# A change to a kernel

A Trainium2 kernel in Tile. Each change is traced through the code before it is run; then its result is given, and at the end why.

## The inputs

From the reference program:

~~~python
D_MODEL = 1024
BATCH = 1
SEQ = 1024
DEPTH = 1
EPS = 1e-6
POOL_WINDOWS = (2, 4, 8, 16)
N_POOL_GROUPS = len(POOL_WINDOWS)
POOL_WIDTH = D_MODEL // 2
POOL_GC = POOL_WIDTH // N_POOL_GROUPS
HEAD_DIM = 64
N_Q_HEADS = (D_MODEL // 2) // HEAD_DIM
N_KV_HEADS = 2
GROUP = N_Q_HEADS // N_KV_HEADS
ATTN_WIDTH = N_Q_HEADS * HEAD_DIM
KV_WIDTH = N_KV_HEADS * HEAD_DIM
WINDOW = 128
BLOCK = 128
NEG_INF = -1e30
ROPE_THETA = 500000.0
ROT_DIM = HEAD_DIM // 4
N_BRANCHES = 2
GATE_WIDTH = N_BRANCHES * D_MODEL
IN_SPLITS = (POOL_WIDTH, POOL_WIDTH + ATTN_WIDTH, POOL_WIDTH + ATTN_WIDTH + KV_WIDTH,
             POOL_WIDTH + ATTN_WIDTH + 2 * KV_WIDTH)
IN_WIDTH = POOL_WIDTH + ATTN_WIDTH + 2 * KV_WIDTH + GATE_WIDTH
D_FF = 4 * D_MODEL
kernel_name = "hybrid_pool_swa_sink_gated_block"
_drawn_inputs = setup_inputs
def setup_inputs(seed: int = 0) -> dict:
    key = jax.random.key(seed)
    ks = jax.random.split(key, 16)
    nrm = jax.random.normal
    f32 = jnp.float32
    def gain(k):
        return 1.0 + 0.1 * nrm(k, (DEPTH, D_MODEL), f32)
    return {
        "x": nrm(ks[0], (BATCH, SEQ, D_MODEL), f32),
        "g_mix_pre": gain(ks[1]),
        "w_in": nrm(ks[2], (DEPTH, D_MODEL, IN_WIDTH), f32) * D_MODEL ** -0.5,
        "b_in": 0.02 * nrm(ks[3], (DEPTH, IN_WIDTH), f32),
        "w_pool": nrm(ks[4], (DEPTH, N_POOL_GROUPS, POOL_GC, POOL_GC), f32) * POOL_GC ** -0.5,
        "pool_scale": 1.0 + 0.1 * nrm(ks[5], (DEPTH, POOL_WIDTH), f32),
        "attn_sinks": 0.5 * nrm(ks[6], (DEPTH, N_Q_HEADS), f32),
        "w_branch_pool": nrm(ks[7], (DEPTH, POOL_WIDTH, D_MODEL), f32) * POOL_WIDTH ** -0.5,
        "w_branch_attn": nrm(ks[8], (DEPTH, ATTN_WIDTH, D_MODEL), f32) * ATTN_WIDTH ** -0.5,
        "w_out": nrm(ks[9], (DEPTH, D_MODEL, D_MODEL), f32) * D_MODEL ** -0.5,
        "g_mix_post": gain(ks[10]),
        "g_mlp_pre": gain(ks[11]),
        "w_up": nrm(ks[12], (DEPTH, D_MODEL, D_FF), f32) * D_MODEL ** -0.5,
        "w_down": nrm(ks[13], (DEPTH, D_FF, D_MODEL), f32) * D_FF ** -0.5,
        "g_mlp_post": gain(ks[14]),
    }
def setup_inputs(seed=0):
    import zlib
    import numpy as np
    out = dict(_drawn_inputs(seed))
    spreads = {}
    factors = {'b_in': 3.3, 'attn_sinks': 8.0}
    for name, (base, spread) in spreads.items():
        noise = np.random.default_rng([zlib.crc32(name.encode()), seed]).standard_normal(out[name].shape)
        drawn = base * np.exp(spread * noise) if base else spread * noise
        out[name] = __import__('jax').numpy.asarray(drawn.astype(out[name].dtype))
    for name, factor in factors.items():
        out[name] = (out[name] * factor).astype(out[name].dtype)
    return out
~~~

## The kernel

This version passes the check below. Parts that the changes do not touch are left out, as marked.

~~~python
import numpy as np
from contextlib import ExitStack
import concourse.bass as bass
import concourse.tile as tile
from concourse import mybir
from concourse._compat import with_exitstack
F32 = mybir.dt.float32
F32R = mybir.dt.float32r
AF = mybir.ActivationFunctionType
ALU = mybir.AluOpType
AX = mybir.AxisListType
P = 128
S = 1024
D = 1024
NT = S // P
NK = D // P
EPS = 1e-6
NEG = -1e30
WINDOWS = (2, 4, 8, 16)
NH = 8
HD = 64
ROT = 16
THETA = 500000.0
F = 4096
NF = F // P
HEAD_ORDER = (0, 4, 1, 5, 2, 6, 3, 7)
PASSES = ((0, 0), (0, 1), (1, 0))
C_ID = 0
C_MASK = C_ID + P
C_COS = C_MASK + 2 * P
C_SIN = C_COS + NT * 8
C_CNT = C_SIN + NT * 8
C_N = C_CNT + 16
V_G = 0
V_BU = V_G + 8
V_BG = V_BU + 4
V_PS = V_BG + 16
V_GM = V_PS + 4
V_N = V_GM + 8
@with_exitstack
def block_kernel(ctx: ExitStack, tc, xt, x, consts, vecs, sinks, b_qkv, g_post, g_mlp_post,
                 w_qkv, w_u, w_g, w_pool, w_bp, w_ba, w_o, w_up, w_dn, x1_dram, spill, y_dram, wbp_dram, f_dram, r_dram, out):
    nc = tc.nc
    act, dve, pool, pe = nc.scalar, nc.vector, nc.gpsimd, nc.tensor
    cp = ctx.enter_context(tc.tile_pool(name="cp", bufs=1))
    bcp = ctx.enter_context(tc.tile_pool(name="bcp", bufs=2))
    st = ctx.enter_context(tc.tile_pool(name="st", bufs=3))
    wp = ctx.enter_context(tc.tile_pool(name="wp", bufs=6))
    sp = ctx.enter_context(tc.tile_pool(name="sp", bufs=3))
    psa_pool = tc.tile_pool(name="psa", bufs=1, space=bass.MemoryType.PSUM)
    psum = {"pool": psa_pool.__enter__(), "bufs": {"sc": 1, "at": 3, "mm": 3}}
    z_dram, u_dram = (spill[i:j] for i, j in ((0, 16), (16, 20)))
    cnt = [0]
    def nm(s):
        cnt[0] += 1
        return f"{s}_{cnt[0]}"
    def stage(shape):
        return st.tile([P] + shape, F32, tag="st", name=nm("st"))
    def wslot(shape):
        return wp.tile([P] + shape, F32R, tag="wh", name=nm("wh"))
    yp_pool = tc.tile_pool(name="yy", bufs=4, side="right")
    yy = yp_pool.__enter__()
    ga_ = ctx.enter_context(tc.tile_pool(name="ga", bufs=6))
    ap_pool = tc.tile_pool(name="ap", bufs=1)
    ap_ = ap_pool.__enter__()
    def at(tag, bufs, shape, dt=F32):
        return ap_.tile([P] + shape, dt, tag=tag, name=nm(tag), bufs=bufs)
    def bank(tag, shape=None):
        return psum["pool"].tile([P] + (shape or [512]), F32, tag=tag, name=nm(tag), bufs=psum["bufs"][tag])
    def small(n=8, tag="sm"):
        return sp.tile([P, n], F32, tag=tag, name=nm(tag))
    def flat(t):
        return t.rearrange("p a b -> p (a b)")
    def f32(ap):
        return ap.bitcast(F32)
    def split(hi, lo, src, eng=dve, first=None):
        if first is None:
            act.copy(hi, src)
        else:
            first.tensor_copy(hi, src)
        eng.tensor_tensor(lo, src, f32(hi), ALU.subtract)
# ... lines 82 to 96 left out
    ROOT_D = D ** -0.5
# ... lines 98 to 114 left out
    cst = cp.tile([P, C_N], F32, name="cst")
    vec = cp.tile([P, V_N], F32, name="vec")
    ssq = cp.tile([P, NT], F32, name="ssq")
    ms1 = cp.tile([P, NT], F32, name="ms1")
    eps_y = cp.tile([P, NT], F32, name="eps_y")
    cp.tile([P, 40], F32, name="room")
    snk = cp.tile([P, NH], F32, name="snk")
    nsnk = cp.tile([P, NH], F32, name="nsnk")
    r1 = cp.tile([P, NT], F32, name="r1")
    eps = cp.tile([P, 1], F32, name="eps")
    dve.memset(eps, EPS)
    pad = sp.tile([P, 32], F32, name="pad", bufs=1)
    dve.memset(pad, NEG)
    ws_first = stage([768])
    nc.scalar.dma_start(ws_first[:, :512], w_qkv[0][:, :512])
    warm = small(1, "warm")
    act.activation(warm, eps, AF.Identity)
    ident = cst[:, C_ID:C_ID + P]
    from_prev = cst[:, C_MASK:C_MASK + P].bitcast(mybir.dt.uint32)
    own_t = cst[:, C_MASK + P:C_MASK + 2 * P]
    neg = pad[:, :1]
    def bcast(src, n):
        t = bcp.tile([P, 1024], F32, tag="bc", name=nm("bc"))
        nc.sync.dma_start(t[:, :n], src.unsqueeze(0).broadcast_to([P, n]))
        return t
    xpool = tc.tile_pool(name="xp", bufs=16, side="right", reuse_waits="tile")
    xp = xpool.__enter__()
    xs_ = []
    wq, wkv = [], []
    zeros = xp.tile([P, 2, 512], F32R, tag="x", name="zeros")
    dve.memset(f32(zeros[:, 0, :]), 0.0)
    def mm_q(n, k, bq):
        for j, (xh, h) in enumerate(PASSES):
            pe.matmul(bq, xs_[k][n // 4][:, xh, n % 4 * P:(n % 4 + 1) * P], wq[k][:, h, :],
                      start=k == 0 and j == 0, stop=k == NK - 1 and j == 2)
    def bkv_of(n):
        return bkv[n // 2 * 2][:, n % 2, :] if n < 4 else bkv[n][:, 0, :]
    def mm_kv(n, k, joint=False):
        for j, (xh, h) in enumerate(PASSES):
            pe.matmul(bkv_of(n), xs_[k][n // 4][:, xh, n % 4 * P:(n % 4 + 1) * P],
                      wkv[k // 2][:, h, k % 2, :], start=k == 0 and j == 0 and not (joint and n % 2),
                      stop=k == NK - 1 and j == 2 and not (joint and n % 2 == 0))
    bq01 = bank("sc", [2, 512])
    bq = {0: bq01[:, 0, :], 1: bq01[:, 1, :], 2: bank("mm"), 3: bank("mm")}
# ... lines 159 to 162 left out
    def token_square(n):
        t = at("s8", 3, [D])
        nc.sync.dma_start(t, x[n])
        act.activation(t, t, AF.Square, accum_out=ssq[:, n:n + 1])
    def cast_x(t, xs, gk, c, o):
        d = slice(c.start - o, c.stop - o)
        act.activation(t[:, 0, d], xs[:, c], AF.Identity, scale=gk)
        dve.scalar_tensor_tensor(t[:, 1, d], xs[:, c], gk, f32(t[:, 0, d]), ALU.mult, ALU.subtract)
    QUARTER, FIRST, SECOND = slice(0, 128), slice(0, 512), slice(512, 1024)
    REST = slice(128, 512)
    owed_x = []
    for k in range(NK):
        xs = at("s4", 4, [S])
        ws = stage([768]) if k else ws_first
        if k == 0:
            nc.sync.dma_start(vec, vecs)
# ... lines 179 to 187 left out
        if k < 2:
            owed_x.append((k, xs))
        elif k == 2:
            for k_, x_ in owed_x:
                nc.sync.dma_start(x_[:, SECOND], xt[k_][:, SECOND])
        halves_ = [xp.tile([P, 2, 512], F32R, tag="x", name=nm("x")) for _ in range(2)]
        gk = vec[:, V_G + k:V_G + k + 1]
        q = wslot([2, 512]) if k < 6 else ga_.tile([P, 2, 512], F32R, tag="ga", name=nm("wq"))
        if k % 2 == 0:
            wkv.append(ga_.tile([P, 2, 2, 256], F32R, tag="ga", name=nm("wkv")))
        kv = wkv[-1]
        xs_.append(halves_)
        if k == 0:
            split(q[:, 0, :], q[:, 1, :], ws[:, :512])
# ... lines 202 to 213 left out
        if k >= 2:
            token_square(k - 2)
        wq.append(q)
        for n in range(4):
            mm_q(n, k, bq[n])
# ... lines 219 to 231 left out
    def pre_qkv(n):
        tf = yy.tile([P, 1024], F32, tag="y", name=nm("y")) if n in (2, 3) else at("qkv", 3, [1024])
# ... lines 234 to 242 left out
        b = sp.tile([P, 10, 2, 8], F32, tag="rb", name=nm("rb"), bufs=1)
# ... lines 244 to 249 left out
    def split_v(src, tag, bufs):
        t = at(tag, bufs, [2, 2, HD], F32R)
        split(t[:, :, 0, :], t[:, :, 1, :], src, pool, pool)
        return t.rearrange("p a l d -> p a (l d)")
# ... lines 254 to 278 left out
    SCALE = HD ** -0.5
    def wide(ap):
        return ap.unsqueeze(1).unsqueeze(1).broadcast_to([P, 2, 2, P])
# ... lines 282 to 299 left out
    def score_prev(n, g):
        s4, other = prev.pop((n, g))
        dve.copy_predicated(s4, wide(from_prev), other)
    def softmax_max(n):
        s8 = scores[n].rearrange("p a b k -> p (a b) k")
        nmx, es, den = (sp.tile([P, NH], F32, tag=t, name=nm(t)) for t in ("nmx", "es", "den"))
        dve.tensor_reduce(nmx, s8, AX.X, ALU.max)
        dve.scalar_tensor_tensor(nmx, nmx, -SCALE, nsnk, ALU.mult, ALU.min)
        dve.tensor_tensor(es, snk, nmx, ALU.add)
        soft[n] = s8, nmx, es, den
    def softmax_exp(n, heads):
        s8, nmx, es, den = soft[n]
        if heads[0] == 0:
            act.activation(es, es, AF.Exp)
        for h in heads:
            act.activation(s8[:, h], s8[:, h], AF.Exp, scale=SCALE, bias=nmx[:, h:h + 1], accum_out=den[:, h:h + 1])
    def softmax_scale(n):
        s8, nmx, es, den = soft.pop(n)
        dve.tensor_tensor(den, den, es, ALU.add)
        dve.reciprocal(den, den)
        dve.tensor_tensor(s8, s8, den.unsqueeze(2).broadcast_to([P, NH, P]), ALU.mult)
    probs = {}
    def attend_t(n):
        s8 = scores.pop(n)
        pt = [at("s4", 4, [NH, P], F32R) for _ in range(2)]
        for kv in range(2):
            b = bank("at", [4, P])
            for m in range(4):
                pe.transpose(b[:, m], s8[:, kv, m], ident)
            split(*(t[:, 4 * kv:4 * kv + 4] for t in pt), b)
        probs[n] = pt, None
    def attend_own(n):
        if n:
            pt = probs[n][0]
            pc = [at("s4", 4, [NH, P], F32R) for _ in range(2)]
            for t, s in zip(pc, pt):
                dve.tensor_tensor(t, f32(s), own_t.unsqueeze(1).broadcast_to([P, NH, P]), ALU.mult)
            probs[n] = pt, pc
    def attend_v(n):
        pt, pc = probs.pop(n)
        yt = yy.tile([P, 2, 4, P], F32, tag="y", name=nm("yt"))
# ... lines 341 to 352 left out
    rb = bcp.tile([P, 1024], F32, tag="bc", name="rb_all")
    def make_rb():
        nc.sync.dma_start(r_dram.rearrange("n p -> p n"), r1)
        nc.sync.dma_start(rb, r_dram.rearrange("n p -> (n p)").unsqueeze(0).broadcast_to([P, S]))
    def load_w(src, shape):
        ws = stage(shape)
        nc.sync.dma_start(ws, src)
        hi, lo = wslot(shape), wslot(shape)
        split(hi, lo, ws)
        return hi, lo
    def mm_fm(bs, whi, wlo, rhs, nk):
        for k in range(nk):
            for th in range(2):
                for hl in range(2):
                    pe.matmul(bs[th], whi[:, k, :], rhs(k, hl, th), start=k == 0 and hl == 0, stop=False)
            for th in range(2):
                pe.matmul(bs[th], wlo[:, k, :], rhs(k, 0, th), start=False, stop=k == nk - 1)
    def xr(k, hl, th):
        return xs_[k][th][:, hl, :]
    OPERAND = {1: "B11", 2: "B21", 3: "B22", 4: "T4", 5: "T1", 6: "T2", 7: "T3"}
    class Pairs:
        def __init__(self, src, big, result, close_first, close0, close1):
            self.src, self.big, self.result = src, big, result
            self.close_first, self.close0, self.close1 = close_first, close0, close1
            self.X = {n: [None] * 4 for n in OPERAND.values()}
            self.raw, self.w, self.sums, self.f0, self.b1 = {}, {}, {}, {}, {}
        def sum_tile(self, p):
            return ga_.tile([P, 2, 4, P], F32, tag="ga", name=nm("ws"))
        def load(self, f, t=None):
            t = stage([NK, P]) if t is None else t
            nc.sync.dma_start(t, self.src[f])
            self.raw[f] = t
        def operand(self, p, i, place=None):
            r0, r1_ = self.raw[2 * p], self.raw.get(2 * p + 1)
            if i in (5, 6, 3):
                if p not in self.sums:
                    self.sums[p] = self.sum_tile(p)
                    dve.tensor_tensor(self.sums[p][:, 0], r1_[:, :4], r1_[:, 4:], ALU.add)
                src, s2 = self.sums[p][:, 0], self.sums[p][:, 1]
                if i == 6:
                    dve.tensor_tensor(s2, src, r0[:, :4], ALU.subtract)
                    src = s2
                elif i == 3:
                    src = r0[:, 4:]
                    dve.tensor_tensor(src, src, s2, ALU.subtract)
            elif i == 7:
                src = r0[:, :4]
                dve.tensor_tensor(src, r0[:, :4], r1_[:, :4], ALU.subtract)
            else:
                src = r0[:, :4] if i == 1 else r0[:, 4:] if i == 2 else r1_[:, 4:]
            if place is None:
                place = self.big if i in (5, 6, 7) and p else wslot
            t = place([2, 4, P])
            split(t[:, 0], t[:, 1], src)
            self.w[p, i] = t
        def prepare(self, p):
            self.load(2 * p)
            self.operand(p, 1)
            self.operand(p, 2)
        def mm(self, b, p, i, kts=range(4), after=False):
            w, xo = self.w[p, i], self.X[OPERAND[i]]
            for kt in kts:
                for j, (wh, xh) in enumerate(PASSES):
                    pe.matmul(b, w[:, wh, kt, :], xo[kt][:, xh, :], start=not after and kt == 0 and j == 0,
                              stop=kt == 3 and j == 2, skip_group_check=after)
        def m1(self, p, b, f=None):
            self.b1[p] = b
            self.mm(b, p, 1)
            self.f0[p] = self.result() if f is None else f
            act.copy(self.f0[p][:, 512:], b)
        def m2(self, p):
            b = self.b1.pop(p)
            self.mm(b, p, 2, after=True)
            self.close_first(self.f0[p][:, :512], b)
        def rest(self, p, f1, b6, b7, b5, done=(), then=None, b4=None):
            f0 = self.f0.pop(p)
            u2 = f0[:, 512:]
            if 6 not in done:
                self.mm(b6, p, 6)
            dve.tensor_tensor(u2, u2, b6, ALU.add)
            if p in self.b1:
                self.f0[p] = f0
                self.m2(p)
            if 7 not in done:
                self.mm(b7, p, 7)
            v7 = f1[:, 512:] if b4 is None else f1[:, :512]
            dve.tensor_tensor(v7, u2, b7, ALU.add)
            if then:
                then()
            self.mm(b5, p, 5)
            dve.tensor_tensor(f1[:, 512:], v7, b5, ALU.add)
            if b4 is None:
                self.mm(b7, p, 4, after=True)
                dve.tensor_tensor(f1[:, :512], u2, b7, ALU.add)
            else:
                self.mm(b4, p, 4)
                dve.tensor_tensor(v7, v7, b4, ALU.add)
            self.close1(2 * p + 1, f1)
            self.mm(b5, p, 3, after=True)
            dve.tensor_tensor(u2, u2, b5, ALU.add)
            self.close0(2 * p, f0)
    wu, wb = {}, {}
    late, todo = [], []
    def flush(todo):
        while todo:
            todo.pop(0)()
    def ar(shape):
        return ga_.tile([P] + shape, F32R, tag="ga", name=nm("ar"))
    def load_wb(gi):
        ws = flat(yy.tile([P, 2, 512], F32, tag="y", name=nm("wb")))
        nc.sync.dma_start(ws, w_bp[gi])
        def part(dj):
            if dj == 0:
                wb[gi] = wslot([D]), wslot([D])
            sl = slice(dj * 512, (dj + 1) * 512)
            hi, lo = (t[:, sl] for t in wb[gi])
            sc = vec[:, V_PS + gi:V_PS + gi + 1]
            act.activation(hi, ws[:, sl], AF.Identity, scale=sc)
            dve.scalar_tensor_tensor(lo, ws[:, sl], sc, f32(hi), ALU.mult, ALU.subtract)
        for dj in range(2):
            todo.append(lambda dj=dj: part(dj))
    def ripe():
        if todo and not held[0]:
            todo.pop(0)()
    def product(p, i):
# ... lines 478 to 486 left out
        if i == 1:
            gt.f0[p] = ga_.tile([P, S], F32, tag="ga", name=nm("f"))
# ... lines 489 to 493 left out
    def wb_half(gi, dj):
        if dj == 0:
            wt[gi] = ga_.tile([P, D], F32, tag="ga", name=nm("wt"))
# ... lines 497 to 506 left out
    wt, wpts, held = {}, [], [False]
    def x_tile(shape):
        return xp.tile([P] + shape, F32R, tag="x", name=nm("ws"))
    def others():
# ... lines 511 to 537 left out
        wpt = bcp.tile([P, 2, 4, P], F32R, tag="bc", name="wpt")
        wpts.append(wpt)
        todo.insert(0, lambda: split(wpt[:, 0], wpt[:, 1], wps))
        def ask(p):
            todo.append(lambda: gt.operand(p, 1, ar if p % 2 else wslot))
            todo.append(lambda: gt.operand(p, 2, x_tile if p < 6 else ar))
        gt.load(4)
        for p in range(8):
# ... lines 546 to 551 left out
            if p < 5:
                gt.load(2 * p + 6)
            if gi not in wb:
                flush(todo)
            yield from wb_half(gi, dj)
            yield from product(p, 2)
    def release():
        held[0] = False
        ripe()
    stream = others()
    owed = [0.0]
    def fill(t):
        owed[0] += t
        while owed[0] > 0:
            c = next(stream, None)
            if c is None:
                owed[0] = 0.0
                return
            owed[0] -= c
# ... lines 571 to 585 left out
    def y_place():
        return flat(yy.tile([P, 2, 512], F32, tag="y", name=nm("t")))
    def gate_close(m, f):
        act.activation(f, f, AF.Sigmoid, bias=vec[:, V_BG + m:V_BG + m + 1])
        nc.scalar.dma_start(z_dram[m], f)
    def gate_close0(m, f):
        gate_close1(m, f)
    def gate_close1(m, f):
        dve.tensor_tensor(f, f, rb, ALU.mult)
        gate_close(m, f)
    def gate_result():
        return flat(yy.tile([P, 2, 512], F32, tag="y", name=nm("z")))
    gt = Pairs([w_g[m] for m in range(16)] + [w_u[m] for m in range(4)], ar, gate_result, None, gate_close0, gate_close1)
    raw_x = {}
    def load_x(kt, place):
        for k in (kt, 4 + kt):
            t = place()
            nc.sync.dma_start(t, xt[k])
            raw_x.setdefault(kt, []).append(t)
    def build_gate(kt, place):
        ab = raw_x.pop(kt)
# ... lines 607 to 622 left out
    def u_sums(p):
        r0, r1_ = gt.raw[2 * p], gt.raw[2 * p + 1]
        t = gt.sums[p] = gt.sum_tile(p)
        dve.tensor_tensor(t[:, 0], r1_[:, :4], r1_[:, 4:], ALU.add)
        dve.tensor_tensor(t[:, 1], t[:, 0], r0[:, :4], ALU.subtract)
        dve.tensor_tensor(r0[:, :4], r0[:, :4], r1_[:, :4], ALU.subtract)
        dve.tensor_tensor(r0[:, 4:], r0[:, 4:], t[:, 1], ALU.subtract)
    def u_split(p, products, place):
        r0, r1_, t = gt.raw[2 * p], gt.raw[2 * p + 1], gt.sums[p]
        src = {6: t[:, 1], 7: r0[:, :4], 5: t[:, 0], 4: r1_[:, 4:], 3: r0[:, 4:]}
        for i in products:
            w = gt.w[p, i] = place([2, 4, P])
            split(w[:, 0], w[:, 1], src[i])
    LOW, HIGH = range(4), range(4, 8)
    with tc.manual_schedule(engines={mybir.EngineType.PE, mybir.EngineType.DVE, mybir.EngineType.Activation}):
# ... lines 638 to 668 left out
        for n in range(NT):
# ... lines 670 to 693 left out
            if n == 5:
                load_x(0, lambda: at("qkv", 3, [S]))
            elif n == 6:
                t0 = build_gate(0, lambda: xp.tile([P, 2, 512], F32R, tag="x", name=nm("T")))
                next(t0)
            elif n == 7:
                next(t0)
                gt.prepare(8)
                gt.load(17)
                load_x(1, y_place)
            held[0] = True
# ... lines 705 to 708 left out
        gt.load(19, ga_.tile([P, NK, P], F32, tag="ga", name=nm("wr")))
        fill(1e3)
        u_sums(8)
        u_split(8, (6, 7, 5), ar)
    ap_pool.__exit__(None, None, None)
    psa_pool.__exit__(None, None, None)
    psum["pool"] = ctx.enter_context(tc.tile_pool(name="ps", bufs=4, space=bass.MemoryType.PSUM,
                                                reuse_waits="tile"))
    psum["bufs"] = {"at": 4, "mm": 4}
    gp_pool = tc.tile_pool(name="gp", bufs=17, reuse_waits="tile")
    gp = gp_pool.__enter__()
    def g32(shape):
        return gp.tile([P] + shape, F32, tag="g", name=nm("g"))
    def gr(shape):
        return gp.tile([P] + shape, F32R, tag="g", name=nm("gr"))
    def u_close(p, f1, b6, b7, b5, b4):
        u2 = gt.f0[p][:, 512:]
        dve.tensor_tensor(u2, u2, b6, ALU.add)
        dve.tensor_tensor(f1[:, :512], u2, b7, ALU.add)
        dve.tensor_tensor(f1[:, 512:], f1[:, :512], b5, ALU.add)
        dve.tensor_tensor(f1[:, :512], f1[:, :512], b4, ALU.add)
        nc.scalar.dma_start(u_dram[2 * p - 15], f1)
    def u_last(p, b5):
        f0 = gt.f0.pop(p)
        dve.tensor_tensor(f0[:, 512:], f0[:, 512:], b5, ALU.add)
        nc.scalar.dma_start(u_dram[2 * p - 16], f0)
    def b32(shape):
        return bcp.tile([P] + shape, F32, tag="bc", name=nm("f"))
    with tc.manual_schedule(engines={mybir.EngineType.PE, mybir.EngineType.DVE, mybir.EngineType.Activation,
                                     mybir.EngineType.SP}):
        gt.m1(8, bank("mm"), b32([S]))
        load_x(2, lambda: g32([S]))
        u_sums(9)
        u_split(8, (4,), wslot)
        gt.m1(9, bank("mm"))
        u_split(9, (6, 7, 5), gr)
        u_split(9, (4,), wslot)
        for p in (8, 9):
            b = gt.b1.pop(p)
            gt.mm(b, p, 2, after=True)
            act.copy(gt.f0[p][:, :512], b)
        ub = {8: [bank("at") for _ in range(4)], 9: [bank("mm") for _ in range(4)]}
        def u_products(kt):
            for p in (8, 9):
                for i, b in zip((6, 7, 5, 4), ub[p]):
                    gt.mm(b, p, i, (kt,))
        u_products(0)
        for kt in (1, 2, 3):
            if kt == 1:
                load_x(3, y_place)
            for _ in build_gate(kt, lambda: gr([2, 512])):
                pass
            if kt == 1:
                for p in (8, 9):
                    u_split(p, (3,), wslot)
            elif kt == 2:
                gt.load(0)
                gt.load(1)
            u_products(kt)
        gt.operand(0, 6)
        uf = [gate_result() for _ in range(2)]
        u_close(8, uf[0], *ub[8])
        gt.f0[0] = gate_result()
        nc.sync.dma_start(gt.f0[0], z_dram[0])
        u_close(9, uf[1], *ub[9])
        gt.mm(ub[8][2], 8, 3, after=True)
        gt.operand(0, 7)
        gt.mm(ub[9][2], 9, 3, after=True)
        u_last(8, ub[8][2])
        gt.load(2)
        gt.load(3, g32([NK, P]))
        u_last(9, ub[9][2])
    asp = [[None, None], [None, None]]
    def load_attn():
        for kh in range(2):
            for th in range(2):
                ws = stage([2, 512])
                nc.sync.dma_start(ws, y_dram[th][:, 2 * kh:2 * kh + 2])
                hi = xp.tile([P, 2, 512], F32R, tag="x", name=nm("yahi"))
                lo = xp.tile([P, 2, 512], F32R, tag="x", name=nm("yalo"))
                split(hi, lo, ws)
                asp[th][kh] = (hi, lo)
    for p in range(8):
        if p + 1 < 8:
            gt.f0[p + 1] = gate_result()
            nc.sync.dma_start(gt.f0[p + 1], z_dram[2 * p + 2])
        if p > 1:
            gt.load(2 * p)
            gt.load(2 * p + 1, g32([NK, P]) if p > 2 else None)
        for i in (6, 7, 5, 4, 3) if p else (5, 4, 3):
            gt.operand(p, i)
        tag = "at" if p % 2 == 0 else "mm"
        gt.rest(p, gate_result(), bank(tag), bank(tag), bank(tag), then=load_attn if p == 7 else None,
                b4=None if p else bank("mm"))
    zg = {}
    def gate_pair(base, j):
        zg[base, j] = [g32([2, 512]) for _ in range(2)]
        for th, t in enumerate(zg[base, j]):
            nc.sync.dma_start(t, z_dram[base + 2 * j:base + 2 * j + 2, :, th * 512:(th + 1) * 512]
                              .rearrange("m p n -> p m n"))
    def branch(w, rhs, base, m):
        if m % 2 == 0:
            gate_pair(base, m // 2)
        z = zg[base, m // 2]
        whi, wlo = load_w(w, [4, P])
        bs = [bank("mm"), bank("mm")]
        mm_fm(bs, whi, wlo, rhs, 4)
        for th in range(2):
            dve.tensor_tensor(z[th][:, m % 2], z[th][:, m % 2], bs[th], ALU.mult)
    def pool_part(gi):
        u = yy.tile([P, S], F32, tag="y", name=nm("d"))
        nc.sync.dma_start(u, u_dram[gi])
        for _ in pool_in(gi, u, y_place):
            pass
        hi = xp.tile([P, S], F32R, tag="x", name=nm("yphi"))
        lo = xp.tile([P, S], F32R, tag="x", name=nm("yplo"))
        split(hi, lo, u)
        ysp[gi] = hi, lo
    gop, wop = {}, {}
    def split_pairs(srcs, place, behind=None):
        ops = [(place([2, 512]), place([2, 512])) for _ in srcs]
        for hi, _ in ops if behind else ():
            pool.tensor_copy(hi[:, 0, :1], behind[:, 0, :1])
        for (hi, lo), t in zip(ops, srcs):
            split(hi, lo, t)
        return ops
    W_Q = {(a, b): w_o[4 * b:4 * b + 4, :, 512 * a:512 * a + 512] for a in range(2) for b in range(2)}
    def wo_load(quad, place, behind=None):
        ts = [place([2, 512]) for _ in range(2)]
        for t in ts if behind else ():
            pool.tensor_copy(t[:, 0, :1], behind[:, 0, :1])
        for j, t in enumerate(ts):
            nc.sync.dma_start(t, W_Q[quad][2 * j:2 * j + 2].rearrange("k p n -> p k n"))
        return ts
    def wo_add(ts, quad):
        for j, t in enumerate(ts):
            pool.dma_start(t, W_Q[quad][2 * j:2 * j + 2].rearrange("k p n -> p k n"), accum_op=ALU.add)
    def a32(shape):
        return ga_.tile([P] + shape, F32, tag="ga", name=nm("s1"))
    def bc32(shape):
        return bcp.tile([P] + shape, F32, tag="bc", name=nm("s3"))
    ysp = {}
    for m in range(8):
        branch(w_ba[m], lambda k, hl, th: asp[th][k // 2][hl][:, k % 2, :], 8, m)
        if m == 4:
            sums = wo_load((1, 0), a32, zg[8, 2][1])
            wo_add(sums, (1, 1))
        if m in (1, 2, 4, 5):
            pool_part({1: 1, 2: 0, 4: 2, 5: 3}[m])
    def merge(j):
        for z, zp in zip(zg[8, j], zg.pop((0, j))):
            dve.tensor_tensor(z, z, zp, ALU.add)
    def merged(kh, th):
        return [zg[8, 2 * kh + j][th] for j in range(2)]
    def x_place(shape):
        return xp.tile([P] + shape, F32R, tag="x", name=nm("wo"))
    b11, b12 = merged(0, 1), merged(0, 0)
    for m in range(8):
        branch(wbp_dram[m], lambda k, hl, th: ysp[k][hl][:, th * 512:(th + 1) * 512], 0, m)
        if m == 4:
            s3 = wo_load((1, 0), bc32, zg[0, 2][1])
            wo_add(s3, (0, 0))
        if m % 2:
            merge(m // 2)
        if m == 0:
            wop[1] = split_pairs(wo_load((0, 0), stage), x_place)
        elif m == 2:
            wop[5] = split_pairs(sums, x_place, zg[0, 1][1])
            wo_add(sums, (0, 0))
        elif m in (4, 6):
            j = m // 2 - 2
            gop.setdefault(1, []).extend(split_pairs(b11[j:j + 1], gr))
            dve.tensor_tensor(b11[j], b11[j], b12[j], ALU.subtract)
    gop[5] = split_pairs(b11, ar)
    xpool.__exit__(None, None, None)
    xqpool = tc.tile_pool(name="xq", bufs=4, side="right", reuse_waits="tile")
    xq = xqpool.__enter__()
    opool = tc.tile_pool(name="wo", bufs=12, side="right", reuse_waits="tile")
    wo = opool.__enter__()
    def o_place(shape):
        return wo.tile([P] + shape, F32R, tag="wo", name=nm("wo"))
    def xq_tile(shape, dt=F32R, name="x1"):
        return xq.tile([P] + shape, dt, tag="x1", name=nm(name))
    def yy_tile(shape, dt=F32R, name="x1"):
        return yy.tile([P] + shape, dt, tag="y", name=nm(name))
    def mean_sq(src_halves, junk_halves):
        a = small(2, "sq")
        for i in range(2):
            act.activation(junk_halves[i], src_halves[i], AF.Square, scale=ROOT_D, accum_out=a[:, i:i + 1])
        b = small()[:, :1]
        dve.tensor_scalar(b, a[:, 0:1], EPS, None, ALU.add)
        r = small(1, "rr")
        rsqrt_sum(r, a[:, 1:2], b)
        return r
    def halves(t):
        return t[:, :512], t[:, 512:]
    hs = [None] * NT
    def wo_mm(i, bs, after=False, blocks=()):
        for t in range(4):
            for kt in range(4):
                for j, (gh, wh) in enumerate(PASSES):
                    pe.matmul(bs[t], gop[i][kt // 2][gh][:, kt % 2, t * P:(t + 1) * P], wop[i][kt // 2][wh][:, kt % 2],
                              start=not after and kt == 0 and j == 0, stop=kt == 3 and j == 2, skip_group_check=after)
                if (t, kt) in blocks:
                    build_first(*blocks[t, kt])
            yield t
    def out_post(n, second):
        t = hs[n]
        src = t[:, :512], second
        xs = stage([D])
        nc.sync.dma_start(xs, x[n])
        r = mean_sq(src, (junk_o, junk_o))
        for dj in range(2):
            sl = slice(dj * 512, (dj + 1) * 512)
            dve.scalar_tensor_tensor(t[:, sl], src[dj], r, gpost_b[:, sl], ALU.mult, ALU.mult)
        dve.tensor_tensor(xs, xs, t, ALU.add)
        nc.sync.dma_start(x1_dram[n], xs)
        act.activation(t, xs, AF.Identity, scale=r1[:, n:n + 1])
    def square_x1(n):
        t = stage([D])
        nc.sync.dma_start(t, x1_dram[n])
        act.activation(t, t, AF.Square, scale=ROOT_D, accum_out=ms1[:, n:n + 1])
    def close_eps():
        dve.tensor_scalar(ms1, ms1, EPS, None, ALU.add)
        dve.tensor_tensor(eps_y, r1, r1, ALU.mult)
        dve.tensor_tensor(eps_y, eps_y, ms1, ALU.mult)
        dve.tensor_tensor(eps_y, eps_y, eps_y, ALU.mult)
        dve.tensor_scalar(eps_y, eps_y, EPS, None, ALU.mult)
    def gain(k):
        return vec[:, V_GM + k:V_GM + k + 1]
    def split_gain(t, src, k):
        act.activation(t[:, 0, :], src, AF.Identity, scale=gain(k))
        dve.scalar_tensor_tensor(t[:, 1, :], src, gain(k), f32(t[:, 0, :]), ALU.mult, ALU.subtract)
    raw = [None] * 4
    def tr_block(th, k, tag="at"):
        b = bank(tag, [4, P])
        for i in range(4):
            pe.transpose(b[:, i, :], hs[4 * th + i][:, k * P:(k + 1) * P], ident)
        return flat(b)
    def build_first(kt, h):
        if h == 0:
            raw[kt] = ga_.tile([P, 2, 512], F32, tag="ga", name=nm("raw"))
        k = 4 * h + kt
        b = tr_block(0, k, "at" if h else "mm")
        t = gr([2, 512])
        split_gain(t, b, k)
        act.activation(raw[kt][:, h, :], b, AF.Identity, scale=gain(k))
        X["B21" if h else "B11"][kt] = t
    def build_second(kt):
        b12, b22 = tr_block(1, kt), tr_block(1, 4 + kt)
        tmp = g32([2, 512])
        r11, r21 = raw[kt][:, 0, :], raw[kt][:, 1, :]
        t3, t2 = tmp[:, 0, :], tmp[:, 1, :]
        act.activation(t3, b12, AF.Identity, scale=gain(kt))
        dve.scalar_tensor_tensor(r11, b12, gain(kt), r11, ALU.mult, ALU.subtract)
        dve.scalar_tensor_tensor(t2, b22, gain(4 + kt), r11, ALU.mult, ALU.subtract)
        dve.scalar_tensor_tensor(t3, b22, gain(4 + kt), t3, ALU.mult, ALU.subtract)
        t = ar([2, 512])
        split_gain(t, b22, 4 + kt)
        X["B22"][kt] = t
        second_parts(kt, (("T2", t2), ("T3", t3)))
        dve.tensor_tensor(r21, r21, t2, ALU.subtract)
    def second_parts(kt, parts):
        for name, src in parts:
            t = (xq_tile([2, 512], name=name) if kt == 0 else
                 fp.tile([P, 2, 512], F32R, tag="T", name=nm(name)))
            split(t[:, 0, :], t[:, 1, :], src)
            X[name][kt] = t
    def build_third(kt):
        second_parts(kt, (("T1", raw[kt][:, 0, :]), ("T4", raw[kt][:, 1, :])))
    def up_close_first(f, b):
        act.activation(f, b, AF.Relu)
    f_odd = {}
    def up_close0(m, f):
        act.activation(f[:, 512:], f[:, 512:], AF.Relu)
        act.activation(f, f, AF.Square)
        def store():
            g = f_odd.pop(m + 1)
            t = g32([2, 512])
            s4 = bcp.tile([P, 1024], F32, tag="bc", name=nm("s4"))[:, :512]
            dve.tensor_tensor(t[:, 0, :], f[:, 512:], g[:, 512:], ALU.add)
            dve.tensor_tensor(t[:, 1, :], t[:, 0, :], f[:, :512], ALU.subtract)
            dve.tensor_tensor(f[:, 512:], f[:, :512], f[:, 512:], ALU.subtract)
            dve.tensor_tensor(s4, g[:, :512], t[:, 1, :], ALU.subtract)
            fd = f_dram[m // 2]
            q = nc.sync if m < NF - 2 else nc.scalar
            q.dma_start(fd[:, 4:6, :], t)
            q.dma_start(fd[:, 0:2, :], f.rearrange("p (a b) -> p a b", b=512))
            q.dma_start(fd[:, 6, :], s4)
        stores.append(store)
    stores = []
    def flush():
        while stores:
            stores.pop()()
    def up_close1(m, f):
        act.activation(f, f, AF.Relu)
        act.activation(f, f, AF.Square)
        f_odd[m] = f
        nc.scalar.dma_start(f_dram[m // 2][:, 2:4, :], f.rearrange("p (a b) -> p a b", b=512))
    def up_big(shape):
        return yy_tile(shape, name="wx")
    class UpPairs(Pairs):
        def sum_tile(self, p):
            return bcp.tile([P, 2, 4, P], F32, tag="bc", name="ws_first") if p == 0 else super().sum_tile(p)
    up = UpPairs(w_up, up_big, lambda: g32([S]), up_close_first, up_close0, up_close1)
    X = up.X
    X4, Y4 = [bank("at") for _ in range(4)], [bank("mm") for _ in range(4)]
    b21, b22 = merged(1, 1), merged(1, 0)
    for n in range(4, NT):
        hs[n] = yy_tile([D], F32)
    for t in wo_mm(1, X4):
        act.copy(hs[4 + t][:, :512], X4[t])
    for p_, q_ in zip(b11, b22):
        dve.scalar_tensor_tensor(p_, p_, -1.0, q_, ALU.mult, ALU.subtract)
    gop[6] = split_pairs(b11, gr)
    wop[6] = split_pairs(sums, wslot)
    wo_add(sums, (0, 1))
# ... lines 1026 to 1029 left out
    for p_, q_ in zip(b12, b22):
        dve.tensor_tensor(p_, q_, p_, ALU.subtract)
    gop[7] = split_pairs(b12, gr)
    wop[7] = split_pairs(s3, o_place)
    gpost_b = bcast(g_post, D)
    act.activation(gpost_b[:, :512], gpost_b[:, :512], AF.Identity, scale=-0.5)
    act.activation(gpost_b[:, 512:], gpost_b[:, 512:], AF.Identity, scale=0.5)
    junk_o = bcp.tile([P, 1024], F32, tag="bc", name="junk_o")[:, :512]
# ... lines 1038 to 1043 left out
    gop[2] = split_pairs(b21, ar)
    wop[2] = split_pairs(wo_load((0, 1), stage), gr)
    for p_, q_ in zip(b11, b21):
        dve.scalar_tensor_tensor(p_, p_, -1.0, q_, ALU.mult, ALU.subtract)
    gop[4] = split_pairs(b11, gr)
    wop[4] = split_pairs(wo_load((1, 1), stage), gr)
    for p in range(3):
        up.prepare(p)
# ... lines 1052 to 1062 left out
    for t in (3,):
        out_post(4 + t, X4[t])
    opool.__exit__(None, None, None)
    fpool = tc.tile_pool(name="fp", bufs=12, side="right", reuse_waits="tile")
    fp = fpool.__enter__()
    NP = NF // 2
    NF0 = 7
    A_OF = {1: 0, 7: 1, 2: 2, 4: 3, 5: 4, 6: 5, 3: 6}
    B_OF = {"B11": (0, 0), "B12": (0, 1), "B21": (1, 0), "B22": (1, 1)}
    NS = NF // 4
# ... lines 1073 to 1075 left out
    def f_block(c, s_):
        return f_rows[s_, c]
    def w_block(name, s_):
        h, dj = B_OF[name]
        return w_rows[s_, h][:, :, dj * 512:(dj + 1) * 512]
    for p in range(3, NF0):
        up.load(2 * p, fp.tile([P, NK, P], F32, tag="T", name=nm("wr")))
    for p in (3, 4):
        for i in (1, 2):
            up.operand(p, i)
    up.load(0)
    up.load(1)
    def first_kt(kt):
        up.mm(b6, 0, 6, (kt,))
        up.mm(b7, 0, 7, (kt,))
# ... lines 1091 to 1121 left out
        up.operand(0, i)
    first_kt(2)
    up.m2(6)
    first_kt(3)
    def load_pair(p):
        up.load(2 * p)
        up.load(2 * p + 1, g32([NK, P]))
    load_pair(1)
    up.rest(0, bcp.tile([P, S], F32, tag="bc", name="f1_first"), b6, b7, bank("at"), done=(6, 7),
            b4=bank("mm"))
    for p in range(1, NP):
        first = p < NF0
        for i in (6, 7, 5, 4, 3) if first else (1, 6, 2, 7, 5, 4, 3):
            up.operand(p, i)
        tag = "at" if p % 2 == 0 else "mm"
        if p == NP - 1:
            for s_, (ft, wt) in ((0, (stage([2, 512]), stage([2, 512]))), (1, (stage([2, 512]), g32([2, 512]))),
                                 (2, (g32([2, 512]), g32([2, 512])))):
                nc.sync.dma_start(ft, f_block(A_OF[1], s_))
                nc.sync.dma_start(wt, w_block("B11", s_))
                early_raw[s_] = ft, wt
            fo = wslot([2, 512]), wslot([2, 512])
            split(*fo, early_raw[0][0])
            wo_ = gr([2, 512]), gr([2, 512])
            split(*wo_, early_raw[0][1])
            opers[1, 0] = fo, wo_
# ... lines 1148 to 1155 left out
        flush()
        up.rest(p, g32([S]), bank(tag), bank(tag), bank(tag))
    flush()
    gfin_b = bcast(g_mlp_post, D)
    act.activation(gfin_b, gfin_b, AF.Identity, scale=-0.5)
    fpool.__exit__(None, None, None)
    gp_pool.__exit__(None, None, None)
    xqpool.__exit__(None, None, None)
    yp_pool.__exit__(None, None, None)
    rpool = tc.tile_pool(name="rp", bufs=24, side="right", reuse_waits="tile")
    rp = rpool.__enter__()
    dl = ctx.enter_context(tc.tile_pool(name="dl", bufs=16, reuse_waits="tile"))
    def acc4(name):
        return [dl.tile([P, 512], F32, tag="acc", name=nm(name), bufs=16) for _ in range(4)]
    def raw_tile():
        return dl.tile([P, 2, 512], F32, tag="raw", name=nm("raw"), bufs=4)
    sq = sp.tile([P, 2, NT], F32, tag="fsq", name="fsq", bufs=1)
    rr = sp.tile([P, NT], F32, tag="frr", name="frr", bufs=1)
    junk = dl.tile([P, 512], F32, tag="junk", name="junk", bufs=1)
    res, xf = {}, {}
    def resident(name, s_):
        t = rp.tile([P, 2, 512], F32, tag="w", name=nm(name))
        nc.sync.dma_start(t, w_block(name, s_))
        res[name, s_] = t
    def streamed(name, s_):
        t = raw_tile()
        nc.sync.dma_start(t, w_block(name, s_))
        return t
    def operands(i, s_):
        if i == 1 and s_ in early_raw:
            ft, wt = early_raw[s_]
        else:
            ft = raw_tile()
            nc.sync.dma_start(ft, f_block(A_OF[i], s_))
            if i == 1:
                resident("B11", s_)
                if s_ - 3 in early_raw:
                    resident("B11", s_ - 3)
                wt = res["B11", s_]
            elif i == 5:
                resident("B12", s_)
                wt = res["B11", s_]
                dve.tensor_tensor(wt, res["B12", s_], wt, ALU.subtract)
            elif i == 2:
                wt = streamed("B21", s_)
            elif i == 3:
                wt = res["B22", s_]
            elif i == 6:
                resident("B22", s_)
                wt = res["B11", s_]
                dve.tensor_tensor(wt, res["B22", s_], wt, ALU.subtract)
            elif i == 7:
                wt = res["B12", s_]
                dve.tensor_tensor(wt, res["B22", s_], wt, ALU.subtract)
            else:
                wt = streamed("B21", s_)
                dve.tensor_tensor(wt, wt, res["B11", s_], ALU.subtract)
        fo = wslot([2, 512]), wslot([2, 512])
        split(*fo, ft)
        wo_ = ar([2, 512]), ar([2, 512])
        split(*wo_, wt)
        opers[i, s_] = fo, wo_
    def down_mm(i, s_, bs, after, order):
        for s2, k2, t in order:
            fo, wo_ = opers[i, s2]
            for j, (fh, wh) in enumerate(PASSES):
                pe.matmul(bs[t], fo[fh][:, k2, t * P:(t + 1) * P], wo_[wh][:, k2, :],
                          start=not after and s2 == 0 and k2 == 0 and j == 0,
                          stop=s2 == NS - 1 and k2 == 1 and j == 2, skip_group_check=after)
    def fin_sq(n, dj, v):
        act.activation(junk, v, AF.Square, scale=ROOT_D, accum_out=sq[:, dj, n:n + 1])
    def fin_gain(dj, o, v):
        dve.tensor_tensor(o, v, gfin_b[:, dj * 512:(dj + 1) * 512], ALU.mult)
    def fin_half(n, dj, v):
        fin_sq(n, dj, v)
        fin_gain(dj, v, v)
    def load_x1(n):
        t = rp.tile([P, 2, 512], F32, tag="w", name=nm("xf"))
        nc.sync.dma_start(flat(t), x1_dram[n])
        xf[n] = t
    def add_eps(ns, dj):
        dve.tensor_tensor(sq[:, dj, ns], sq[:, dj, ns], eps_y[:, ns], ALU.add)
    def fin_out(n, hv):
        for dj in (1, 0):
            o = xf[n][:, dj, :]
            dve.scalar_tensor_tensor(o, hv[dj][n % 4], rr[:, n:n + 1], o, ALU.mult, ALU.add)
            (nc.scalar if dj and n == NT - 1 else nc.sync).dma_start(out[n][:, dj * 512:(dj + 1) * 512], o)
    PRODUCTS = (1, 5, 6, 3, 7, 2, 4)
    LATE = 3
# ... lines 1245 to 1247 left out
    AHEAD = 2
    for j in range(1, AHEAD):
        operands(*steps[j])
    for j, (i, s_) in enumerate(steps):
        if j + AHEAD < len(steps):
            operands(*steps[j + AHEAD])
        if s_ == 0 and i in (1, 5, 2):
# ... lines 1255 to 1293 left out
        if i == 7:
            add_eps(slice(4, NT), 1)
            for n in range(NT):
                load_x1(n)
    rpool.__exit__(None, None, None)
def _layout(inputs):
    a = {k: np.asarray(v) for k, v in inputs.items()}
    f = np.float32
    c = np.ascontiguousarray
    w_in, b_in = a["w_in"][0], a["b_in"][0]
    q = w_in[:, 512:1024].reshape(D, NH, HD)[:, HEAD_ORDER, :].reshape(D, 512)
    bq = b_in[512:1024].reshape(NH, HD)[list(HEAD_ORDER)].reshape(512)
    def fm(w, nm_):
        kk = w.shape[0] // P
        return c(w.reshape(kk, P, nm_, P).transpose(2, 1, 0, 3))
    x = a["x"][0]
    consts = np.zeros((P, C_N), f)
    consts[:, C_ID:C_ID + P] = np.eye(P, dtype=f)
    consts[:, C_MASK:C_MASK + P] = np.triu(np.ones((P, P), f), 1)
    consts[:, C_MASK + P:C_MASK + 2 * P] = np.triu(np.ones((P, P), f))
    inv = f(THETA) ** (-np.arange(0, ROT, 2, dtype=f) / f(ROT))
    ang = np.arange(S, dtype=f)[:, None] * inv[None, :].astype(f)
    for col, t in ((C_COS, np.cos(ang)), (C_SIN, np.sin(ang))):
        consts[:, col:col + NT * 8] = t.reshape(NT, P, 8).transpose(1, 0, 2).reshape(P, NT * 8)
    consts[:, C_CNT:C_CNT + 16] = (f(1.0) / np.arange(1, 17, dtype=f))[None, :]
    vecs = np.concatenate([
        a["g_mix_pre"][0].reshape(8, P).T,
        b_in[:512].reshape(4, P).T,
# ... lines 1322 to 1344 left out
def kernel(**inputs):
# ... lines 1346 to 1349 left out
    for name, arr in _layout(inputs):
        arrays[f"in_{name}_dram"] = np.ascontiguousarray(arr)
        args.append(nc.dram_tensor(f"in_{name}_dram", arr.shape, F32, kind="ExternalInput").ap())
    x1 = nc.dram_tensor("x1_dram", (NT, P, D), F32, kind="Internal").ap()
    spill = nc.dram_tensor("spill_dram", (20, P, S), F32, kind="Internal").ap()
    yd = nc.dram_tensor("y_dram", (2, P, 4, 512), F32, kind="Internal").ap()
    wbp = nc.dram_tensor("wbp_dram", (8, P, 4, P), F32, kind="Internal").ap()
    fd = nc.dram_tensor("f_dram", (NF // 2, P, 7, 512), F32, kind="Internal").ap()
    rd = nc.dram_tensor("r_dram", (NT, P), F32, kind="Internal").ap()
    out = nc.dram_tensor("out_0_dram", (NT, P, D), F32, kind="ExternalOutput").ap()
# ... lines 1360 to 1364 left out
~~~

## The check

Each version is built for the chip and then run in the instruction-level simulator with its race detector on. The run must end, and the outputs must be finite and agree with the reference within bounds. A version can fail by a data race, a semaphore race, a deadlock, NaN or inf, wrong values, a read of memory that it has not written, or a refusal by the build. The simulator fills memory that was never written with NaN and refuses most reads of bytes that still belong to an earlier tile. Tile gives a tile its slot at its first write; tiles of one tag take their slots in the order in which the code first writes them, while other ready work may be reordered; a deadlock over slots is found when the kernel is built. The race detector takes semaphore waits and drains, with what follows from them, as order. Queue order serves between TensorE's matmuls and transposes, except in the row-tile case below; on another engine it does not order a compute instruction's write after an earlier compute instruction's read, whatever the distance. It also counts as data races, when nothing orders them, two engines on one PSUM bank and 32-partition quadrant, reads included; two matmuls from different row tiles of one tiling mode into one bank and quadrant; and two Pool instructions in which different Q7 cores both read or both write the same 16 partitions, the cores being counted from each operand's start partition. A wait on an engine's compute instruction covers its earlier compute instructions. Most reads of SBUF or PSUM bytes last written under another tensor's name are refused, padding included.

## Change 1, to the kernel above

~~~diff
--- before.py
+++ after.py
@@ -61,10 +61,18 @@
     yp_pool = tc.tile_pool(name="yy", bufs=4, side="right")
     yy = yp_pool.__enter__()
     ga_ = ctx.enter_context(tc.tile_pool(name="ga", bufs=6))
+    gp_pool = tc.tile_pool(name="gp", bufs=14, reuse_waits="tile")
+    gp = gp_pool.__enter__()
     ap_pool = tc.tile_pool(name="ap", bufs=1)
     ap_ = ap_pool.__enter__()
     def at(tag, bufs, shape, dt=F32):
+        if np.prod(shape) == 1024:
+            return gp.tile([P] + shape, dt, tag="g", name=nm(tag))
         return ap_.tile([P] + shape, dt, tag=tag, name=nm(tag), bufs=bufs)
+    def g32(shape):
+        return gp.tile([P] + shape, F32, tag="g", name=nm("g"))
+    def gr(shape):
+        return gp.tile([P] + shape, F32R, tag="g", name=nm("gr"))
     def bank(tag, shape=None):
         return psum["pool"].tile([P] + (shape or [512]), F32, tag=tag, name=nm(tag), bufs=psum["bufs"][tag])
     def small(n=8, tag="sm"):
@@ -715,12 +723,10 @@
     psum["pool"] = ctx.enter_context(tc.tile_pool(name="ps", bufs=4, space=bass.MemoryType.PSUM,
                                                 reuse_waits="tile"))
     psum["bufs"] = {"at": 4, "mm": 4}
-    gp_pool = tc.tile_pool(name="gp", bufs=17, reuse_waits="tile")
-    gp = gp_pool.__enter__()
-    def g32(shape):
-        return gp.tile([P] + shape, F32, tag="g", name=nm("g"))
-    def gr(shape):
-        return gp.tile([P] + shape, F32R, tag="g", name=nm("gr"))
+    g3_pool = tc.tile_pool(name="g3", bufs=3, reuse_waits="tile")
+    g3_ = g3_pool.__enter__()
+    def g3(shape):
+        return g3_.tile([P] + shape, F32, tag="g3", name=nm("g3"))
     def u_close(p, f1, b6, b7, b5, b4):
         u2 = gt.f0[p][:, 512:]
         dve.tensor_tensor(u2, u2, b6, ALU.add)
@@ -776,7 +782,7 @@
         gt.mm(ub[9][2], 9, 3, after=True)
         u_last(8, ub[8][2])
         gt.load(2)
-        gt.load(3, g32([NK, P]))
+        gt.load(3, g3([NK, P]))
         u_last(9, ub[9][2])
     asp = [[None, None], [None, None]]
     def load_attn():
@@ -794,7 +800,7 @@
             nc.sync.dma_start(gt.f0[p + 1], z_dram[2 * p + 2])
         if p > 1:
             gt.load(2 * p)
-            gt.load(2 * p + 1, g32([NK, P]) if p > 2 else None)
+            gt.load(2 * p + 1, g3([NK, P]) if p > 2 else None)
         for i in (6, 7, 5, 4, 3) if p else (5, 4, 3):
             gt.operand(p, i)
         tag = "at" if p % 2 == 0 else "mm"
@@ -802,7 +808,7 @@
                 b4=None if p else bank("mm"))
     zg = {}
     def gate_pair(base, j):
-        zg[base, j] = [g32([2, 512]) for _ in range(2)]
+        zg[base, j] = [(g3 if (base, j) == (0, 3) else g32)([2, 512]) for _ in range(2)]
         for th, t in enumerate(zg[base, j]):
             nc.sync.dma_start(t, z_dram[base + 2 * j:base + 2 * j + 2, :, th * 512:(th + 1) * 512]
                               .rearrange("m p n -> p m n"))
@@ -1125,7 +1131,7 @@
     first_kt(3)
     def load_pair(p):
         up.load(2 * p)
-        up.load(2 * p + 1, g32([NK, P]))
+        up.load(2 * p + 1, g3([NK, P]))
     load_pair(1)
     up.rest(0, bcp.tile([P, S], F32, tag="bc", name="f1_first"), b6, b7, bank("at"), done=(6, 7),
             b4=bank("mm"))
@@ -1159,6 +1165,7 @@
     gfin_b = bcast(g_mlp_post, D)
     act.activation(gfin_b, gfin_b, AF.Identity, scale=-0.5)
     fpool.__exit__(None, None, None)
+    g3_pool.__exit__(None, None, None)
     gp_pool.__exit__(None, None, None)
     xqpool.__exit__(None, None, None)
     yp_pool.__exit__(None, None, None)
~~~

### Trace

Step 1. The hunks, in the diff's order.
- Pools: `gp` (tag "g", `bufs=14`, 4 KiB slots, `reuse_waits="tile"`) now opens before `ap`. `at` sends every shape of product 1024 to tag "g", dropping its tag and bufs. `g32` and `gr` move up.
- Middle: the old 17-slot `gp` goes. `g3` (tag "g3", 3 slots) opens above `gp` after `ap` has closed.
- Gate loop: `gt.load(3, ...)` and `gt.load(2 * p + 1, ...)` take g3 tiles.
- `gate_pair`: only `(0, 3)` takes g3, the others stay on "g".
- `load_pair`: the odd raw weight tile of the up projection takes g3.
- End: `g3_pool` closes just before `gp_pool`.

Step 2. Does the pool stack nest? The left side opens as cp, bcp, st, wp, sp, ga, gp, ap. `ap_pool.__exit__` pops the top, then g3 opens above gp. At the end g3 closes, then gp, and `dl` opens after that. The right side (yy, xp, then xq and wo, then fp, at the end rp) is untouched. The nesting is last in, first out, so this closes.

Step 3. Does the space fit? The common part in the middle is xp 64, wp 24, st 12, bcp 8, yy 16 and ga 24, which is 148 KiB. The old `gp` added 68, and 14 + 3 slots add the same 68, so the middle is unchanged and passed. In the first phase the sum is 148 + 56 plus the small `cp` and `sp` pools and the remaining small `ap` tiles, where the three printed large tags s4, s8 and qkv held 4 + 3 + 3 = 10 slots. The remaining `ap` tags sit partly in left-out lines, so that total cannot be formed.

Step 4. Are the redirected tiles legal? `s8` from `token_square` ([1024]), `s4` ([S] and [NH, P]) and `qkv` ([1024] and [S]) are all 4096 bytes per partition, F32 or F32R. All fit one slot of "g". `split_v` uses [2, 2, 64], 256 elements, and stays in `ap`. Each new tile is written by the same DMA or engine write as before, under its own name. No unwritten read arises here.

Step 5. Do the first-phase tiles deadlock in one tag? The three printed tags held at most 10 live, against 14 slots now. Tiles of size 1024 under left-out tags may add to this; the printed lines do not show it. No fault is established here.

Step 6. Does the merge phase fit 14? `zg[8, j]` for j = 0..3 holds 8 tiles, which live on as b11, b12, b21 and b22. At m = 4 of the second branch loop `zg[0, 2]` adds 2 and `split_pairs(b11[0:1], gr)` adds 2, giving 12. At m = 6 `zg[0, 3]` is in g3 and `gop[1]` reaches 4 tiles, again 12. This stage fits.

Step 7. Does the output projection fit? `gop[1]` is freed after `wo_mm(1, X4)`. For `gop[7]`, `dve.tensor_tensor(p_, q_, p_, ALU.subtract)` overwrites b12 from b22. In code order b11, b12, b21 and b22 (8), gop[6] (4) and gop[7] (4) make 16, so some of them must retire first. Later `wop[2]`, `gop[4]` and `wop[4]` take 4 each and need earlier products to have retired. The `wo_mm` calls that retire them are in left-out lines, so nothing is charged here.

Step 8. Does the up projection fit 14? Count tag "g" by the printed lines.
- `build_first` does `t = gr([2, 512])` and `X["B21" if h else "B11"][kt] = t` for kt 0..3 and h 0..1: 8 tiles. Products 1 and 2 read them in every pair up to `NP - 1` = 15, so none of them is freed before the last pairs.
- `up` is built with result `lambda: g32([S])`, and `m1` does `self.f0[p] = self.result() if f is None else f`. Each `f0[p]` lives from `m1(p)` until `rest(p)` closes it.
- `NF0 = 7`. In the loop `first = p < NF0` leaves out operands 1 and 2, so pairs 0..6 had products 1 and 2 prepared earlier. `up.m2(6)` stands before `up.rest(0, ...)`. It closes into `self.f0[6]`, so `m1(6)` was issued before `rest(0)`.

With pairs 0..6 started, f0 takes 7 tiles. The sum is 8 + 7 = 15, with 14 slots.

Step 9. Does any g3 move relieve that peak? `load_pair` alone moved here: one raw tile per pair. Neither `gr` in `build_first` nor the result lambda was changed. The old pool held 15, one `tmp` from `build_second`'s `g32([2, 512])`, and a raw tile, which is 17 of 17. The count agrees with the constant of the passing code. The three g3 slots cannot lend themselves to "g".

Step 10. Could a "g" tile be freed before the 15th write? The earliest f0 is freed after `rest(0)`: `self.close0(2 * p, f0)` and then its store. `rest(0)` needs T1 to T4 for all kt, which `build_second` makes through `tmp`, another "g" tile. In code order f0[6] is written by `act.copy(self.f0[p][:, 512:], b)` before `m2(6)`, hence before `rest(0)`. Slots of a tag go out in code order. So the 15th first write waits for a release that follows `rest(0)`, and `rest(0)` follows that write. That is a cycle, and the build meets it when slots are assigned. The exact `m1` calls are in left-out lines 1091 to 1121; a call passing `f` from another pool would lower the count.

Step 11. Is there a similar squeeze earlier? In the second manual block `u_split(9, (6, 7, 5), gr)` holds 3 tiles until `u_products(3)`. `build_gate` takes tiles for kt 1, 2 and 3. If each places T1 to T4, 3 + 12 = 15 again exceeds 14, and product 9's operands are freed only after pair 8's, which need all four. `build_gate` is partly left out, so this is a second possible place of the same kind.

Step 12. Weighing. Nesting, dtypes and the merge stage hold. The order of accesses stays with Tile, so races are not suggested. The fault ranked first is too few slots under tag "g", with 15 or more tiles held at once by the up projection and perhaps by the gate sums. The forecast is a slot deadlock found at build; the doubt lies in the left-out calls, and a smaller one in first-phase space.

Verdict before the run: it deadlocks (chance of passing: 22 in 100).

### Result

The version deadlocked.

~~~text
DeadlockException: Deadlock detected!
Tile gr_392_2285 (needed by I-2286, InstTensorCopy from kernel.py::86) is waiting for a slot of tag 'g' of pool 'gp' (bufs=14); all of that tag's slots are held by gr_363_2105, gr_364_2108, gr_365_2111, gr_377_2184, gr_378_2187, gr_379_2190, gr_380_2193, gr_383_2231, gr_384_2234, gr_385_2237, gr_386_2240, gr_389_2276, gr_390_2279, gr_391_2282.
If the tiles on a line above must be live at the same time, raise bufs= for their tag or give some of them another tag.
  line 1367, in kernel: with tile.TileContext(nc) as tc:
~~~

## Trying a fix

Step 11's place: `gr_363` to `gr_365` are product 9's three operands; 377-380, 383-386 and 389-391 are gate sums; `gr_392` is the fifteenth tile for 14 slots. The operands need other slots. Step 8's peak, and likely the last pair's early loads, need the same relief.

~~~diff
--- before.py
+++ after.py
@@ -726,6 +726,6 @@
     g3_pool = tc.tile_pool(name="g3", bufs=3, reuse_waits="tile")
     g3_ = g3_pool.__enter__()
-    def g3(shape):
-        return g3_.tile([P] + shape, F32, tag="g3", name=nm("g3"))
+    def g3(shape, dt=F32):
+        return g3_.tile([P] + shape, dt, tag="g3", name=nm("g3"))
     def u_close(p, f1, b6, b7, b5, b4):
         u2 = gt.f0[p][:, 512:]
@@ -748,5 +748,5 @@
         u_split(8, (4,), wslot)
         gt.m1(9, bank("mm"))
-        u_split(9, (6, 7, 5), gr)
+        u_split(9, (6, 7, 5), lambda shape: g3(shape, F32R))
         u_split(9, (4,), wslot)
         for p in (8, 9):
@@ -957,5 +957,5 @@
         k = 4 * h + kt
         b = tr_block(0, k, "at" if h else "mm")
-        t = gr([2, 512])
+        t = g3([2, 512], F32R) if kt == 3 else gr([2, 512])
         split_gain(t, b, k)
         act.activation(raw[kt][:, h, :], b, AF.Identity, scale=gain(k))
@@ -1142,5 +1142,5 @@
         tag = "at" if p % 2 == 0 else "mm"
         if p == NP - 1:
-            for s_, (ft, wt) in ((0, (stage([2, 512]), stage([2, 512]))), (1, (stage([2, 512]), g32([2, 512]))),
+            for s_, (ft, wt) in ((0, (stage([2, 512]), stage([2, 512]))), (1, (stage([2, 512]), g3([2, 512]))),
                                  (2, (g32([2, 512]), g32([2, 512])))):
                 nc.sync.dma_start(ft, f_block(A_OF[1], s_))
~~~

The gate sums then hold 12 of 14 slots, and `g3`, otherwise idle until `gt.load(3, ...)`, holds the three operands. In the up projection 6 operands, 7 `f0` and one `tmp` or store tile make 14; `g3` keeps two operands and one raw tile. The last pair likely reaches 14 too: 6, pair 14's two, four early tiles, `f0[15]` and the store tile. These counts leave no spare slot, and left-out calls may add one. Chance of passing: 66 in 100.

The patched version passed the check.

The run confirms that the build now ends and the check passes in the simulator; the patched version was not run on a chip. The patch cures the slot fault. The `kt == 3` and early-load hunks rest partly on left-out lines, and no run tested them alone.

"product 9's three operands" should read pair 9's, for products 6, 7 and 5. Given up: two kept operands leave one `g3` slot for `load_pair`, so successive raw tiles cannot overlap.

## Why change 1 failed

Live tiles of one tag need a slot each, and a tile whose release comes, in a fixed engine order, behind work that needs an earlier write cannot lend its slot to that write. This follows from the build's slot rule and the manual order of the block. Before the change the tag had 17 slots, so the 15 tiles fitted with two to spare.

On a chip. The build stops while the instructions are being ordered, so no program exists and nothing reaches a chip.

The trace in hindsight. The forecast of a slot deadlock was right, but the fault ranked first was not the one met. Step 11 named the real one as a second place, with the proviso "If each places T1 to T4"; the run bears that out.

Step 12's ranking, "held at once by the up projection and perhaps by the gate sums", is the wrong way round: the gate sums stop the build first. Steps 8 to 10 rest on left-out `m1` calls and were not tested alone; the patched version moves the two `kt == 3` tiles to `g3`, so its pass does not show whether that peak was real. Step 9's "17 of 17" is likewise untested. Step 10's "T1 to T4 for all kt, which `build_second` makes through `tmp`" does not hold for `T1`, whose source `r11` does without `tmp`. `build_third` splits `T1` and `T4` from `raw`, but `T4`'s source `r21` has `t2`, a half of `tmp`, subtracted in `build_second`. The total that step 3 left open and the first phase of step 5 caused no refusal, since the patched version passes with both unchanged.

To carry over. When a shared tag loses slots or gains tiles, recount every stage that draws on it in program order, adding operands read until the last trip to tiles kept from all trips; here the gate stage needed 3 + 12 tiles and had 14 slots.
